# A change to a kernel

A Trainium2 kernel in Tile. Each change is traced through the code before it is run; then its result is given, and at the end why.

## The inputs

From the reference program:

~~~python
D_MODEL = 1024
BATCH = 1
SEQ = 1024
DEPTH = 2
GRID_W = 64
ROPE_THETA = 10000.0
EPS = 1e-6
NEG_INF = -1e30
Q_BLOCK = 128
MLA_HEADS = 4
MLA_Q_RANK = 192
MLA_KV_RANK = 128
MLA_NOPE_DIM = 64
MLA_ROPE_DIM = 32
MLA_V_DIM = 64
DIFF_HEADS = 4
DIFF_QK_DIM = 32
DIFF_V_DIM = 64
SWA_Q_HEADS = 4
SWA_KV_HEADS = 2
SWA_GROUP = SWA_Q_HEADS // SWA_KV_HEADS
SWA_HEAD_DIM = 64
WINDOW = 128
SWA_BLOCK = 128
NA_HEADS = 4
NA_HEAD_DIM = 64
NA_ROWS_MAX = 8
NA_COLS = 16
D_FF = 4 * D_MODEL
A_OUT = MLA_HEADS * MLA_V_DIM
B_OUT = DIFF_HEADS * DIFF_V_DIM
C_OUT = SWA_Q_HEADS * SWA_HEAD_DIM
D_OUT = NA_HEADS * NA_HEAD_DIM
MIX_WIDTH = A_OUT + B_OUT + C_OUT + D_OUT
IN_COLS = sum(IN_SPLIT_WIDTHS)
kernel_name = 'hybrid_parallel_head_group_encoder'
_drawn_inputs = setup_inputs
def setup_inputs(seed: int = 0) -> dict:
    key = jax.random.key(seed)
    ks = jax.random.split(key, 24)
    f32 = jnp.float32
    L = DEPTH
    def nrm(k, shape, scale):
        return jax.random.normal(k, shape, f32) * scale
    def gain(k, shape):
        return 1.0 + 0.05 * jax.random.normal(k, shape, f32)
    return {
        'x': nrm(ks[0], (BATCH, SEQ, D_MODEL), 1.0),
        'norm1_g': gain(ks[1], (L, D_MODEL)),
        'w_in': nrm(ks[2], (L, D_MODEL, IN_COLS), D_MODEL ** -0.5),
        'mla_q_norm_g': gain(ks[3], (L, MLA_Q_RANK)),
        'mla_w_uq': nrm(ks[4], (L, MLA_Q_RANK, MLA_HEADS * (MLA_NOPE_DIM + MLA_ROPE_DIM)), MLA_Q_RANK ** -0.5),
        'mla_kv_norm_g': gain(ks[5], (L, MLA_KV_RANK)),
        'mla_w_uk': nrm(ks[6], (L, MLA_KV_RANK, MLA_HEADS * MLA_NOPE_DIM), MLA_KV_RANK ** -0.5),
        'mla_w_uv': nrm(ks[7], (L, MLA_KV_RANK, MLA_HEADS * MLA_V_DIM), MLA_KV_RANK ** -0.5),
        'diff_lambda_q1': nrm(ks[8], (L, DIFF_QK_DIM), 0.1),
        'diff_lambda_k1': nrm(ks[9], (L, DIFF_QK_DIM), 0.1),
        'diff_lambda_q2': nrm(ks[10], (L, DIFF_QK_DIM), 0.1),
        'diff_lambda_k2': nrm(ks[11], (L, DIFF_QK_DIM), 0.1),
        'diff_subln_g': gain(ks[12], (L, DIFF_V_DIM)),
        'swa_sinks': nrm(ks[13], (L, SWA_Q_HEADS), 0.5),
        'na_rpb': nrm(ks[14], (L, NA_HEADS, 2 * NA_ROWS_MAX - 1, 2 * NA_COLS - 1), 0.1),
        'out_g_mla': gain(ks[15], (L, A_OUT)),
        'out_g_swa': gain(ks[16], (L, C_OUT)),
        'out_g_na': gain(ks[17], (L, D_OUT)),
        'w_out': nrm(ks[18], (L, MIX_WIDTH, D_MODEL), MIX_WIDTH ** -0.5),
        'norm2_g': gain(ks[19], (L, D_MODEL)),
        'w_up': nrm(ks[20], (L, D_MODEL, D_FF), D_MODEL ** -0.5),
        'w_down': nrm(ks[21], (L, D_FF, D_MODEL), D_FF ** -0.5),
        'final_norm_g': gain(ks[22], (D_MODEL,)),
    }
def setup_inputs(seed=0):
    import zlib
    import numpy as np
    out = dict(_drawn_inputs(seed))
    spreads = {}
    factors = {'mla_q_norm_g': 3.214,
     'diff_lambda_q1': 3.061,
     'diff_lambda_k1': 3.862,
     'diff_subln_g': 3.44,
     'swa_sinks': 8.0,
     'out_g_mla': 3.482,
     'out_g_swa': 3.324,
     'out_g_na': 3.584}
    for name, (base, spread) in spreads.items():
        noise = np.random.default_rng([zlib.crc32(name.encode()), seed]).standard_normal(out[name].shape)
        drawn = base * np.exp(spread * noise) if base else spread * noise
        out[name] = __import__('jax').numpy.asarray(drawn.astype(out[name].dtype))
    for name, factor in factors.items():
        out[name] = (out[name] * factor).astype(out[name].dtype)
    return out
~~~

## The kernel

This version passes the check below. Parts that the changes do not touch are left out, as marked.

~~~python
# ... lines 1 to 5 stand in the diff
from concourse import mybir
F = mybir.dt.float32
R = mybir.dt.float32r
I32 = mybir.dt.int32
AF = mybir.ActivationFunctionType
ALU = mybir.AluOpType
AX = mybir.AxisListType.X
P = 128
S = 1024
DM = 1024
DFF = 4096
EPS = 1e-6
NEG = -1e30
C_CQ, C_CKV, C_KR = 0, 192, 320
C_BQ, C_BK, C_BV = 352, 608, 864
C_CQ2, C_CK, C_CV = 1120, 1376, 1504
C_DQ, C_DK, C_DV = 1632, 1888, 2144
def host_constants():
# ... lines 24 to 33 left out
    c32, s32 = tables(32)
# ... lines 35 to 37 left out
    swa = np.zeros((P, 3, P), np.float32)
# ... lines 39 to 43 left out
    na = np.full((P, 6, P), NEG, np.float32)
# ... lines 45 to 47 left out
    ):
        na[:, slot][np.broadcast_to(ok, (P, P))] = 0.0
    return {
        "c32": c32, "s32": s32, "c64": c64, "s64": s64, "swa": swa, "na": na,
        "ident": np.eye(P, dtype=np.float32),
    }
# ... lines 54 to 60 stand in the diff
        self.big = pool(name="big", bufs=16)
# ... lines 62 to 83 stand in the diff
        (eng or self.nc.vector).tensor_tensor(out=out, in0=a, in1=b, op=op)
    def split(self, hi, lo, src, scale=None, eng=None):
        nc = self.nc
        if scale is None:
# ... lines 88 to 97 stand in the diff
        wh = self.wp.tile([P, nk, cols], R, tag="wh", name="wh")
        wl = self.wp.tile([P, nk, cols], R, tag="wl", name="wl")
        if view is None:
            self.split(wh[:rows], wl[:rows], st[:rows], eng=self.nc.gpsimd)
        else:
            for o, i in view(st[:rows]):
                self.split(o(wh[:rows]), o(wl[:rows]), i, eng=self.nc.gpsimd)
        return wh, wl
    def wcols(self, w, c0, m=P, view=None):
        out = []
        for c in range(2):
            src = w[c * 512:(c + 1) * 512, c0:c0 + m].rearrange("(k p) m -> p k m", p=P)
            wh, wl = self.weights(src, 4, m, view)
            out += [(wh[:, k], wl[:, k]) for k in range(4)]
        return out
    def product(self, ps, ws, xs, n0, n=512):
        mm = self.nc.tensor.matmul
        last = len(ws) - 1
        for k, ((wh, wl), (xh, xl)) in enumerate(zip(ws, xs)):
            sl = slice(n0, n0 + n)
            mm(ps, wh, xh[:, sl], start=k == 0, stop=False)
            mm(ps, wh, xl[:, sl], start=False, stop=False)
            mm(ps, wl, xh[:, sl], start=False, stop=k == last)
    def rsqrt_cols(self, ms):
        nc = self.nc
        n = ms.shape[1]
        r = self.cp.tile([P, n], F, tag="rs_r", name="rs_r")
        t = self.cp.tile([P, n], F, tag="rs_t", name="rs_t")
        nc.vector.tensor_scalar(r.bitcast(I32), ms.bitcast(I32), -0.5, 1597463007.0, ALU.mult, ALU.add)
        for _ in range(3):
            nc.vector.scalar_tensor_tensor(out=t, in0=r, scalar=-0.5, in1=r, op0=ALU.mult, op1=ALU.mult)
            self.tt(t, t, ms)
            nc.vector.scalar_tensor_tensor(out=r, in0=t, scalar=1.5, in1=r, op0=ALU.add, op1=ALU.mult)
        return r
    def rstd_cols(self, sqs, count, rhs):
        nc = self.nc
        g = rhs.shape[1]
        ps = self.tr_ps([P, 8 * g])
        for t in range(8):
            for i, (sq, rows) in enumerate(sqs):
                nc.tensor.matmul(ps[:, t * g:(t + 1) * g], sq[:rows, t * P:(t + 1) * P], rhs[:rows],
                                 start=i == 0, stop=i == len(sqs) - 1)
        ms = self.cp.tile([P, 8 * g], F, tag="ms", name="ms")
        nc.vector.tensor_scalar(ms, ps, 1.0 / count, EPS, ALU.mult, ALU.add)
        return self.rsqrt_cols(ms)
    def rows_of(self, col):
        n = col.shape[1]
        ps = self.tr_ps([n, P])
        self.nc.tensor.transpose(ps, col, self.ident)
        sb = self.cp.tile([n, P], F, tag="rows", name="rows")
        self.nc.vector.tensor_copy(sb, ps)
        dr = self.dram.tile([n, P], F, tag="rows", bufs=4, name="drows")
        self.store(dr, sb)
        return dr
    def spread(self, dst, rows, j=0, g=1):
        src = rows.rearrange("(t g) p -> g t p", g=g)[j]
        n = dst.shape[0]
        self.load(dst.rearrange("p (t q) -> p t q", t=8), src.partition_broadcast(n))
    def setup(self):
# ... lines 157 to 159 left out
        self.ones = self.const.tile([P, 2], F, name="ones")
# ... lines 161 to 165 left out
        self.rb = self.const.tile([P, S], F, name="rb")
        self.zero = self.const.tile([P, 512], R, name="zero")
        nc.vector.memset(self.zero.bitcast(F), 0.0)
        L = self.layers
# ... lines 170 to 176 left out
        self.gout = {n: cols("out_g_" + n, 2) for n in ("mla", "swa", "na")}
        self.gkv = cols("mla_kv_norm_g", 1)
        self.gq = self.const.tile([P, L, 2], F, name="g_q")
        self.gsub = self.const.tile([P, L], F, name="g_sub")
# ... lines 181 to 212 left out
    def load_x(self, pool, g, rb, tile):
        nc = self.nc
        self.x = [self.xp.tile([P, S], F, tag="x", name=f"x{k}") for k in range(8)]
        xs = [(tile(f"xh{k}"), tile(f"xl{k}")) for k in range(8)]
        ms = self.cp.tile([P, 8], F, tag="ms", name="ms")
        for half in range(2):
            tok = []
            for t in range(4):
# ... lines 221 to 223 left out
                sq = pool.tile([P, DM], F, tag="sq", bufs=1, name="sq")
# ... lines 225 to 240 left out
    def squares(self, pool, tiles):
        acc = None
        for x in tiles:
            s = pool.tile([P, S], F, tag="sq", bufs=2, name="sq")
# ... lines 245 to 254 left out
    def normed(self, pool, g, rb, tile):
        xs = []
        for k in range(8):
            h, l = tile(f"xh{k}"), tile(f"xl{k}")
            self.split(h, l, self.x[k], scale=g[:, k:k + 1])
            xs.append((h, l))
        acc = self.squares(pool, self.x)
        r = self.rstd_cols([(acc, P)], DM, self.ones[:, 0:1])
        self.spread(rb, self.rows_of(r))
        return xs
# ... lines 265 to 272 stand in the diff
        for k in range(8):
            self.store(saved[k], self.x[k])
# ... lines 275 to 328 stand in the diff
        while live:
            for s, n in list(live):
                for _ in range(n):
                    if next(s, None) is None:
                        live.remove((s, n))
                        break
    def table(self, name, rb):
        out = []
        for n in "cs":
            t = self.pp.tile([P, S], F, tag="tab" + n, bufs=1, name="tab" + n)
            self.load(t, self.d[n + name])
            self.tt(t, t, rb)
            out.append(t)
        return out
    def part(self, dt=F):
        return self.pp.tile([P, 512], dt, tag="part", bufs=6, name="part")
# ... lines 345 to 349 left out
    def emit_parts(self, src, dst, rows=slice(0, P)):
        h, l = self.part(R), self.part(R)
        self.split(h[rows], l[rows], src, eng=self.nc.gpsimd)
# ... lines 353 to 365 left out
        sl = slice(n * 512, n * 512 + 512)
# ... lines 367 to 373 left out
    def proj_rope(self, w_in, c0, xs, tabs, g, f, dst, scale):
        ws = self.wcols(w_in, c0, view=self.rope_view(g, f))
        for n in range(2):
            ps = self.mm_ps()
            self.product(ps, ws, xs, n * 512)
            self.rope_out(ps, n, tabs, dst, scale)
    def halves(self, ws, xs, rb, grid, scale=None):
# ... lines 381 to 388 left out
        ys = [self.part(), self.part()]
# ... lines 390 to 398 left out
    def proj_grid(self, ws, xs, rb, dst, scale):
        for n, y in self.halves(ws, xs, rb, True):
            sl = slice(n * 512, n * 512 + 512)
            if scale is not None:
                self.nc.gpsimd.tensor_scalar(y, y, scale, None, ALU.mult)
            self.emit_parts(y, [(dst[0][:, sl], dst[1][:, sl], slice(0, P))])
    def proj_v(self, ws, xs, rb, dst, grid=False):
        nc = self.nc
        for n, y in self.halves(ws, xs, rb, grid):
            ps = self.mm_ps()
            for k in range(4):
                nc.tensor.transpose(ps[:, k * P:(k + 1) * P], y[:, k * P:(k + 1) * P], self.ident)
            src = ps.rearrange("p (k h d) -> p k h d", k=4, h=2)
            for j in range(2):
                v = self.part(R).rearrange("p (k h e) -> p k h e", k=2, h=2)
                s = src[:, 2 * j:2 * j + 2]
                nc.scalar.activation(v[..., 0:64], s, AF.Copy)
                self.tt(v[..., 64:128], s, v.bitcast(F)[..., 0:64], ALU.subtract)
# ... lines 417 to 427 stand in the diff
            rows = slice(c * 512, c * 512 + 512)
            v = lambda a, b: w_in[rows, a:b].rearrange("(k p) m -> p k m", p=P)
            nc.gpsimd.memset(st, 0.0)
            self.load(st[:, :, 0:64], v(128, 192))
            self.load(st[:, :, 64:80], v(C_KR, C_KR + 16))
            self.load(st[:, :, 96:112], v(C_KR + 16, C_KR + 32))
            wh = self.wp.tile([P, 4, P], R, tag="wh", name="wh")
            wl = self.wp.tile([P, 4, P], R, tag="wl", name="wl")
# ... lines 436 to 448 stand in the diff
            self.tt(y[64:80], y[64:80], t2[64:80], ALU.add)
            self.tt(y[96:112], y[96:112], t2[96:112], ALU.subtract)
# ... lines 451 to 487 stand in the diff
            st = self.wp.tile([P, 2, n], F, tag="ws", bufs=2, name="ws")
            for i, (r0, r1) in enumerate(((0, 128), (128, 192))):
                self.load(st[:r1 - r0, i].rearrange("p (h e) -> p h e", h=h1 - h0), uq[r0:r1, h0:h1, e0:e1])
            wh = self.wp.tile([P, 2, n], R, tag="wh", name="wh")
            wl = self.wp.tile([P, 2, n], R, tag="wl", name="wl")
            for i, r in enumerate((128, 64)):
# ... lines 494 to 496 left out
                else:
                    for o, s in view(sv):
                        self.split(o(hv), o(lv), s, eng=nc.gpsimd)
            return [(wh[:, 0], wl[:, 0]), (wh[:64, 1], wl[:64, 1])]
        ws = uq_tile(0, 4, 64, 96, self.rope_view(4, 16))
        for n in range(2):
# ... lines 503 to 518 stand in the diff
            self.emit_parts(y, [(dst[0][:, sl], dst[1][:, sl], slice(0, P))])
    def stack(self, dt=R):
# ... lines 521 to 528 stand in the diff
        r = self.col("rz", 8)
        self.nc.vector.reciprocal(r, z)
        self.spread(dst, self.rows_of(r))
    def rz_tile(self):
        return self.ap.tile([P, S], F, tag="rz", bufs=2, name="rz")
    def ypair(self):
        return self.ap.tile([P, S], F, tag="y", bufs=2, name="y")
    def scores(self, passes, qt, ps):
        for n in range(2):
            for i, (q, k) in enumerate(passes):
                self.nc.tensor.matmul(ps[:, n * 512:(n + 1) * 512], q[:, qt * P:(qt + 1) * P],
                                      k[:, n * 512:(n + 1) * 512], start=i == 0, stop=i == len(passes) - 1)
# ... lines 541 to 547 stand in the diff
        nc = self.nc
        for j in range(4):
            t = self.tr_ps()
            for k in range(2):
# ... lines 552 to 559 stand in the diff
                sl = slice(k * 256, k * 256 + 256)
                nc.tensor.matmul(pv[:, n0:n0 + 256], v[:, kt], h[:, sl], start=kt == 0, stop=False)
                nc.tensor.matmul(pv[:, n0:n0 + 256], v[:, kt], lo[:, sl], start=False, stop=kt == 7)
    def dense(self, heads):
# ... lines 564 to 573 stand in the diff
        for head in heads:
            tile_probs, v, y, j, done = head()
            for g in range(4):
                probs = [tile_probs(g * 2 + i) for i in range(2)]
# ... lines 578 to 587 left out
    def attn_b(self, l, t, qb, kb, vb, out):
        nc = self.nc
        pair = {}
        def head(h2):
            if h2 == 0:
                pair["y"], pair["rz"] = self.ypair(), self.rz_tile()
            y, rz = pair["y"], pair["rz"]
            qk = []
            for c in range(2):
# ... lines 597 to 599 left out
                for i, (a, b) in enumerate(((0, 0), (0, 1), (1, 0))):
                    self.load(qf[i * 32:(i + 1) * 32], qb[a, t, :, g])
                    self.load(kf[i * 32:(i + 1) * 32], kb[b, t, :, g])
                qk.append([(q[0:96], k[0:96])])
            v = self.vtile(vb[2 * t + h2])
            z = [self.col("z0", 8), self.col("z1", 8)]
# ... lines 606 to 612 stand in the diff
                nc.vector.reciprocal(c, z[1][:, qt:qt + 1])
                nc.vector.tensor_scalar(c, c, z[0][:, qt:qt + 1], self.nlam[:, l:l + 1], ALU.mult, ALU.mult)
                nc.vector.scalar_tensor_tensor(out=ps[0], in0=ps[1], scalar=c, in1=ps[0],
                                               op0=ALU.mult, op1=ALU.add)
# ... lines 617 to 620 left out
        yield from self.dense([lambda h2=h2: head(h2) for h2 in range(2)])
        y, rz = pair["y"], pair["rz"]
        self.tt(y, y, rz, eng=nc.gpsimd)
        sq = self.rz_tile()
        nc.scalar.activation(sq, y, AF.Square)
        r = self.rows_of(self.rstd_cols([(sq, P)], 64, self.pairs))
        rb = self.rz_tile()
# ... lines 628 to 635 stand in the diff
            t, h2 = divmod(h, 2)
            if h2 == 0:
                out.append((self.ypair(), self.rz_tile()))
            y, rz = out[t]
            tl = []
            for nope, rope in (((qn[0, t], qr[0, :, h])), (kn[0, t], krd[0]),
                               (qn[1, t], qr[1, :, h]), (kn[1, t], krd[1])):
                s = self.stack()
                self.load(s.bitcast(F)[0:64], nope[h2 * 64:(h2 + 1) * 64])
                self.load(s.bitcast(F)[64:96], rope)
                tl.append(s[0:96])
            qh, kh, ql, kl = tl
            passes = [(qh, kh), (qh, kl), (ql, kh)]
# ... lines 649 to 655 stand in the diff
                self.denominators(z, rz[h2 * 64:(h2 + 1) * 64])
                if h2:
# ... lines 658 to 664 stand in the diff
        tiles = {}
        def score(i):
# ... lines 667 to 673 stand in the diff
            finish(ps[:, :w], tiles[i][:, s0 * P:s0 * P + w], i)
        def parts(kb):
            t = self.tr_ps()
            i0, i1 = max(kb - 1, 0), min(kb + 1, 7)
            for i in range(i0, i1 + 1):
# ... lines 679 to 686 stand in the diff
            h, l, i0, i1 = part
            q0, q1 = max(i0, half * 4), min(i1, half * 4 + 3) + 1
            src = slice((q0 - i0) * P, (q1 - i0) * P)
            dst = pv[:, (q0 - half * 4) * P:(q1 - half * 4) * P]
            mm(dst, v[:, kb], h[:, src], start=False, stop=False)
            mm(dst, v[:, kb], l[:, src], start=False, stop=kb == 4 + 3 * half)
        score(0)
        yield True
        pv = self.zeroed()
        held = []
        for kb in range(8):
            if kb < 7:
                score(kb + 1)
            part = parts(kb)
            if kb in (3, 4):
                held.append(part)
            if kb <= 4:
                apply(pv, 0, kb, part)
# ... lines 705 to 736 stand in the diff
                    self.load(rel[r * 8:(r + 1) * 8], self.rp[l][:, h, 15 - r:31 - r])
                rv = rel.rearrange("p r (s c) -> p s r c", s=3)
                for a in range(2):
                    bv = bias[:, 3 * a:3 * a + 3].rearrange("p s (r c) -> p s r c", c=8)
                    self.tt(bv, bv, rv, ALU.add, nc.gpsimd)
                kk, qs = self.stack(), self.stack()
                rows = slice(h2 * 64, (h2 + 1) * 64)
# ... lines 744 to 748 left out
                def finish(ps, p, i):
                    b0 = {0: 4, 7: 3}.get(i, 0)
                    w = ps.shape[1]
                    nm = self.col("nb")
                    nc.vector.tensor_tensor_reduce(
                        out=p, in0=ps, in1=bias[:, b0:b0 + w // P].rearrange("p a b -> p (a b)"),
                        scale=-1.0, scalar=3e38, op0=ALU.add, op1=ALU.min, accum_out=nm)
# ... lines 756 to 777 stand in the diff
                for i in range(2):
                    self.load(qs.bitcast(F)[i * 64:(i + 1) * 64], qc[i, kv, :, g])
                z, es = self.col("z0", 8), self.col("z1", 8)
                sink = self.sink[:, l, h:h + 1]
                def finish(ps, p, i):
                    w = ps.shape[1]
                    s0 = 1 if i == 0 else 0
                    m, nm = self.col("mx"), self.col("nb")
                    nc.vector.tensor_tensor_reduce(
                        out=p, in0=ps, in1=mask[:, s0:s0 + w // P].rearrange("p a b -> p (a b)"),
                        scale=1.0, scalar=-3e38, op0=ALU.add, op1=ALU.max, accum_out=m)
                    nc.vector.tensor_scalar(nm, m, sink, -1.0, ALU.max, ALU.mult)
                    nc.scalar.activation(p, p, AF.Exp, bias=nm, accum_out=z[:, i:i + 1])
                    nc.scalar.activation(es[:, i:i + 1], sink, AF.Exp, bias=nm)
                yield from self.banded(qs, qs[0:64], kk, kl[0:64], v, y, g, finish)
                self.tt(z, z, es, ALU.add)
# ... lines 794 to 807 stand in the diff
            self.nc.scalar.activation(s, y, AF.Square)
            if acc is None:
                acc = s
            else:
                self.tt(acc, acc, s, ALU.add)
        rb = tile()
        self.spread(rb, self.rows_of(self.rstd_cols([(acc, P)], 256, self.ones[:, 0:1])))
        for t, y in enumerate(ys):
# ... lines 816 to 822 stand in the diff
                acts = []
                for f in range(4):
                    ws = self.wcols(d["w_up"][l], (g * 4 + f) * P)
                    h = self.big_tile(R, "ah")
                    lo = self.big_tile(R, "al")
# ... lines 828 to 839 left out
                for m in range(8):
                    src = d["w_down"][l][g * 512:(g + 1) * 512, m * P:(m + 1) * P]
                    wh, wl = self.weights(src.rearrange("(k p) m -> p k m", p=P), 4, P)
                    ws = [(wh[:, k], wl[:, k]) for k in range(4)]
                    for n in range(2):
                        ps = self.mm_ps()
                        self.product(ps, ws, acts, n * 512)
                        sl = slice(n * 512, n * 512 + 512)
# ... lines 848 to 854 stand in the diff
                nc.scalar.activation(self.x[k], self.x[k], AF.Copy, scale=self.gfin[:, k:k + 1])
            for t in range(8):
                o = fp.tile([P, DM], F, tag="o", bufs=2, name="o")
                for n in range(2):
                    ps = self.mm_ps()
# ... lines 860 to 895 left out
~~~

## The check

Each version is built for the chip and then run in the instruction-level simulator with its race detector on. The run must end, and the outputs must be finite and agree with the reference within bounds. A version can fail by a data race, a semaphore race, a deadlock, NaN or inf, wrong values, a read of memory that it has not written, or a refusal by the build. The simulator fills memory that was never written with NaN and refuses most reads of bytes that still belong to an earlier tile. Tile gives a tile its slot at its first write; tiles of one tag take their slots in the order in which the code first writes them, while other ready work may be reordered; a deadlock over slots is found when the kernel is built. The race detector takes semaphore waits and drains, with what follows from them, as order. Queue order serves between TensorE's matmuls and transposes, except in the row-tile case below; on another engine it does not order a compute instruction's write after an earlier compute instruction's read, whatever the distance. It also counts as data races, when nothing orders them, two engines on one PSUM bank and 32-partition quadrant, reads included; two matmuls from different row tiles of one tiling mode into one bank and quadrant; and two Pool instructions in which different Q7 cores both read or both write the same 16 partitions, the cores being counted from each operand's start partition. A wait on an engine's compute instruction covers its earlier compute instructions. Most reads of SBUF or PSUM bytes last written under another tensor's name are refused, padding included.

## Change 1, to the kernel above

~~~diff
--- before.py
+++ after.py
@@ -1,5 +1,6 @@
 import math
-from contextlib import ExitStack
+from contextlib import ExitStack, contextmanager
+from itertools import chain
 import numpy as np
 import concourse.bass as bass
 import concourse.tile as tile
@@ -54,7 +55,7 @@
 class Trunk:
     def __init__(self, ctx, tc, d, out, layers=2):
         self.ctx, self.tc, self.nc, self.d, self.out, self.layers = ctx, tc, tc.nc, d, out, layers
-        self.wide, self.turn = True, 0
+        self.turn, self.alone = 0, False
         pool = lambda **k: ctx.enter_context(tc.tile_pool(**k))
         self.const = pool(name="const", bufs=1)
         self.xp = pool(name="xp", bufs=8)
@@ -62,22 +63,24 @@
         self.wp = pool(name="wp", bufs=3)
         self.cp = pool(name="cols", bufs=2)
         self.dram = pool(name="dram", bufs=1, space=bass.MemoryType.DRAM)
-        self.psum = pool(name="psum", bufs=1, space=bass.MemoryType.PSUM)
     def load(self, out, in_):
         self.nc.sync.dma_start(out, in_)
     def store(self, out, in_):
         self.nc.sync.dma_start(out, in_)
+    @contextmanager
+    def banks(self, **n):
+        self.phase = getattr(self, "phase", 0) + 1
+        with self.tc.tile_pool(name=f"ps{self.phase}", bufs=1, space=bass.MemoryType.PSUM,
+                               reuse_waits="tile") as self.psum:
+            self.nbanks = n
+            yield
+    def bank(self, tag, shape=(P, 512)):
+        return self.psum.tile(list(shape), F, tag=tag, bufs=self.nbanks[tag], name=tag)
     def mm_ps(self):
         self.turn += 1
-        if self.wide and self.turn % 3:
-            return self.tr_ps()
-        return self.psum.tile([P, 512], F, tag="mm", bufs=1, name="mm")
+        return self.bank("tr" if self.alone and self.turn % 3 else "mm")
     def tr_ps(self, shape=(P, 512)):
-        return self.psum.tile(list(shape), F, tag="tr", bufs=2, name="tr")
-    def st_ps(self, shape=(P, 1024)):
-        return self.psum.tile(list(shape), F, tag="st", bufs=2, name="st", padded_shape=[P, 1024])
-    def pv_ps(self, tag="pv"):
-        return self.psum.tile([P, 512], F, tag=tag, bufs=1, name="pv")
+        return self.bank("tr", shape)
     def big_tile(self, dt, name):
         return self.big.tile([P, S], dt, tag="big", name=name)
     def tt(self, out, a, b, op=ALU.mult, eng=None):
@@ -88,10 +91,9 @@
             nc.scalar.activation(hi, src, AF.Copy)
             self.tt(lo, src, hi.bitcast(F), ALU.subtract, eng)
         else:
-            a = nc.scalar.activation(hi, src, AF.Copy, scale=scale)
-            b = nc.vector.scalar_tensor_tensor(
+            nc.scalar.activation(hi, src, AF.Copy, scale=scale)
+            nc.vector.scalar_tensor_tensor(
                 out=lo, in0=src, scalar=scale, in1=hi.bitcast(F), op0=ALU.mult, op1=ALU.subtract)
-            return a, b
     def weights(self, src, nk, cols, view=None, rows=P):
         st = self.wp.tile([P, nk, cols], F, tag="ws", bufs=2, name="ws")
         self.load(st[:rows], src)
@@ -265,8 +267,8 @@
     def attention(self, l):
         nc, tc, d = self.nc, self.tc, self.d
         rb = self.rb
-        self.wide = True
-        with tc.tile_pool(name=f"n1_{l}", bufs=1, reuse_waits="tile") as np_:
+        sbuf = lambda name: tc.tile_pool(name=f"{name}{l}", bufs=1, reuse_waits="tile")
+        with self.banks(mm=6, tr=2), sbuf("n1") as np_:
             first = self.load_x if l == 0 else self.normed
             xs = first(np_, self.g1[:, l], rb, lambda n: self.big_tile(R, n))
         saved = self.dram.tile([8, P, S], F, tag="saved", bufs=1, name="saved")
@@ -275,54 +277,79 @@
         w_in = d["w_in"][l]
         dr = lambda shape, name: self.dram.tile(shape, F, tag=name, bufs=1, name=name)
         mix = [None] * 8
-        with tc.tile_pool(name=f"att{l}", bufs=1, reuse_waits="tile") as self.ap:
-            with tc.tile_pool(name=f"proj{l}", bufs=1, reuse_waits="tile") as self.pp:
+        qb, kb, vb = dr([2, 2, 2, 4, 16, S], "qb"), dr([2, 2, 2, 4, 16, S], "kb"), dr([4, P, 8, P], "vb")
+        qd, kd, vd = dr([2, 2, P, S], "qd"), dr([2, 2, P, S], "kd"), dr([4, P, 8, P], "vd")
+        qc, kc, vc = dr([2, 2, 2, 2, 32, S], "qc"), dr([2, 2, 2, 32, S], "kc"), dr([2, P, 8, P], "vc")
+        lat, krd = dr([2, 3, P, S], "lat"), dr([2, 2, 16, S], "krd")
+        qa = dr([2, 2, P, S], "qan"), dr([2, 2, 4, 16, S], "qar")
+        ka, va = dr([2, 2, P, S], "kan"), dr([4, P, 8, P], "va")
+        def proj_b(t):
+            self.proj_rope(w_in, C_BQ + t * P, xs, tabs, 4, 16, qb[:, t], 32 ** -0.5)
+            yield True
+            self.proj_rope(w_in, C_BK + t * P, xs, tabs, 4, 16, kb[:, t], None)
+            yield True
+            self.proj_v(self.wcols(w_in, C_BV + t * P), xs, rb, vb[2 * t:2 * t + 2])
+            yield True
+        def proj_d():
+            for t in range(2):
+                self.proj_grid(self.wcols(w_in, C_DQ + t * P), xs, rb, qd[:, t], 0.125)
+                yield True
+                self.proj_grid(self.wcols(w_in, C_DK + t * P), xs, rb, kd[:, t], None)
+                yield True
+                self.proj_v(self.wcols(w_in, C_DV + t * P), xs, rb, vd[2 * t:2 * t + 2], grid=True)
+                yield True
+        def proj_c():
+            tabs = self.table("64", rb)
+            for t in range(2):
+                self.proj_rope(w_in, C_CQ2 + t * P, xs, tabs, 2, 32, qc[:, t], 0.125)
+                yield True
+            self.proj_rope(w_in, C_CK, xs, tabs, 2, 32, kc, None)
+            yield True
+            self.proj_v(self.wcols(w_in, C_CV), xs, rb, vc)
+            yield True
+        y = {}
+        with sbuf("proj") as self.pp:
+            with self.banks(mm=1, tr=2, st=2, pv=1), sbuf("attb") as self.ap:
+                self.nprob = 5
                 tabs = self.table("32", rb)
-                qb, kb = dr([2, 2, 2, 4, 16, S], "qb"), dr([2, 2, 2, 4, 16, S], "kb")
-                vb = dr([4, P, 8, P], "vb")
-                yb = []
+                self.alone = True
+                for _ in proj_b(0):
+                    pass
+                self.alone = False
+                y["b"] = []
+                rows = []
+                self.interleave(
+                    [chain.from_iterable(self.attn_b(l, t, qb, kb, vb, y["b"]) for t in range(2)),
+                     chain.from_iterable([proj_b(1), self.proj_latent(l, w_in, xs, rb, tabs, lat, krd, rows), proj_d()])],
+                    (4, 3))
+            with self.banks(mm=2, tr=2, sb=3, pv=1), sbuf("attdc") as self.lp:
+                y["d"], y["c"] = [], []
+                self.interleave([self.attn_d(l, qd, kd, vd, y["d"]), proj_c()], (7, 1))
+                self.interleave(
+                    [self.attn_c(l, qc, kc, vc, y["c"]), self.latent_up(l, lat, rows, qa, ka, va)], (4, 1))
                 for t in range(2):
-                    self.proj_rope(w_in, C_BQ + t * P, xs, tabs, 4, 16, qb[:, t], 32 ** -0.5)
-                    self.proj_rope(w_in, C_BK + t * P, xs, tabs, 4, 16, kb[:, t], None)
-                    self.proj_v(self.wcols(w_in, C_BV + t * P), xs, rb, vb[2 * t:2 * t + 2])
-                    self.wide = False
-                    for _ in self.attn_b(l, t, qb, kb, vb, yb):
-                        pass
-                lat, krd = dr([3, P, S], "lat"), dr([2, 2, 16, S], "krd")
-                self.proj_latent(w_in, xs, rb, tabs, lat, krd)
-                qd, kd = dr([2, 2, P, S], "qd"), dr([2, 2, P, S], "kd")
-                vd = dr([4, P, 8, P], "vd")
-                for t in range(2):
-                    self.proj_grid(self.wcols(w_in, C_DQ + t * P), xs, rb, qd[:, t], 0.125)
-                    self.proj_grid(self.wcols(w_in, C_DK + t * P), xs, rb, kd[:, t], None)
-                    self.proj_v(self.wcols(w_in, C_DV + t * P), xs, rb, vd[2 * t:2 * t + 2], grid=True)
-                tabs = self.table("64", rb)
-                qc, kc = dr([2, 2, 2, 2, 32, S], "qc"), dr([2, 2, 2, 32, S], "kc")
-                vc = dr([2, P, 8, P], "vc")
-                for t in range(2):
-                    self.proj_rope(w_in, C_CQ2 + t * P, xs, tabs, 2, 32, qc[:, t], 0.125)
-                self.proj_rope(w_in, C_CK, xs, tabs, 2, 32, kc, None)
-                self.proj_v(self.wcols(w_in, C_CV), xs, rb, vc)
-                qa, ka, va = self.latent_up(l, lat)
-                for t in range(2):
-                    mix[2 + t] = self.mixed(yb[t], None, self.gsub[:, l:l + 1])
-            with tc.tile_pool(name=f"late{l}", bufs=1, reuse_waits="tile") as self.lp:
-                streams = [self.attn_a(l, qa, ka, krd, va, mix), self.attn_dc(l, qd, kd, vd, qc, kc, vc, mix)]
-                self.interleave(streams, (1, 4))
-                a, b = self.mix_done
-                with tc.issue_after(a.ins), tc.issue_after(b.ins):
-                    self.mix_group(mix, 0, self.last_a, self.gout["mla"][:, l], self.rz_tile)
-        self.wide = True
-        for m in range(8):
-            x = self.xp.tile([P, S], F, tag="x", name=f"x{m}")
-            self.load(x, saved[m])
-            ws = self.wcols(d["w_out"][l], m * P)
-            for n in range(2):
-                ps = self.mm_ps()
-                self.product(ps, ws, mix, n * 512)
-                sl = slice(n * 512, n * 512 + 512)
-                self.tt(x[:, sl], ps, x[:, sl], ALU.add)
-            self.x[m] = x
+                    yt = self.lp.tile([P, S], F, tag="mt", bufs=3, name="mt")
+                    self.load(yt, y["b"][t])
+                    mix[2 + t] = self.mixed(yt, None, self.gsub[:, l:l + 1])
+                self.mix_group(mix, 6, y["d"], self.gout["na"][:, l], self.lp)
+                self.mix_group(mix, 4, y["c"], self.gout["swa"][:, l], self.lp)
+        with self.banks(tr=3, st=2, pv=1), sbuf("atta") as self.ap:
+            self.nprob = 7
+            y["a"] = []
+            for _ in self.attn_a(l, qa, ka, krd, va, y["a"]):
+                pass
+            self.mix_group(mix, 0, y["a"], self.gout["mla"][:, l], self.ap)
+        with self.banks(mm=8):
+            for m in range(8):
+                x = self.xp.tile([P, S], F, tag="x", name=f"x{m}")
+                self.load(x, saved[m])
+                ws = self.wcols(d["w_out"][l], m * P)
+                for n in range(2):
+                    ps = self.mm_ps()
+                    self.product(ps, ws, mix, n * 512)
+                    sl = slice(n * 512, n * 512 + 512)
+                    self.tt(x[:, sl], ps, x[:, sl], ALU.add)
+                self.x[m] = x
     @staticmethod
     def interleave(streams, counts):
         live = list(zip(streams, counts))
@@ -417,11 +444,28 @@
                 k0 = n * 4 + 2 * j
                 for h in range(2):
                     self.store(dst[h][:, k0:k0 + 2], v.bitcast(F)[:, :, h])
-    def proj_latent(self, w_in, xs, rb, tabs, lat, krd):
-        nc = self.nc
-        for i, c0 in ((0, C_CQ), (2, C_CKV)):
+    def latent_parts(self, y, g, rows, n, dst, squares):
+        nc = self.nc
+        sl = slice(n * 512, n * 512 + 512)
+        sq = self.part()
+        nc.scalar.activation(sq[:rows], y[:rows], AF.Square)
+        ps = self.tr_ps([P, 4])
+        for t in range(4):
+            nc.tensor.matmul(ps[:, t:t + 1], sq[:rows, t * P:(t + 1) * P], self.ones[:rows, 0:1],
+                             start=True, stop=True)
+        nc.vector.tensor_copy(squares[:, n * 4:n * 4 + 4], ps)
+        h, lo = self.part(R), self.part(R)
+        self.split(h[:rows], lo[:rows], y[:rows], scale=g[:rows])
+        self.store(dst[0, :rows, sl], h.bitcast(F)[:rows])
+        self.store(dst[1, :rows, sl], lo.bitcast(F)[:rows])
+    def proj_latent(self, l, w_in, xs, rb, tabs, lat, krd, rows_out):
+        nc = self.nc
+        squares = {}
+        for i, c0, g in ((0, C_CQ, self.gq[:, l, 0:1]), (2, C_CKV, self.gkv[:, l])):
+            squares[i] = self.col("sq%d" % i, 8)
             for n, y in self.halves(self.wcols(w_in, c0), xs, rb, False):
-                self.store(lat[i][:, n * 512:n * 512 + 512], y)
+                self.latent_parts(y, g, P, n, lat[:, i], squares[i])
+            yield True
         ws = []
         for c in range(2):
             st = self.wp.tile([P, 4, P], F, tag="ws", bufs=2, name="ws")
@@ -436,13 +480,14 @@
             self.split(wh, wl, st, eng=nc.gpsimd)
             ws += [(wh[:, k], wl[:, k]) for k in range(4)]
         c, s = tabs
+        squares[1] = self.col("sq1", 8)
         for n in range(2):
             ps = self.mm_ps()
             self.product(ps, ws, xs, n * 512)
             sl = slice(n * 512, n * 512 + 512)
             y, t2 = self.part(), self.part()
             self.tt(y[0:64], ps[0:64], rb[0:64, sl])
-            self.store(lat[1, 0:64, sl], y[0:64])
+            self.latent_parts(y, self.gq[:, l, 1:2], 64, n, lat[:, 1], squares[1])
             self.tt(y[64:112], ps[64:112], c[64:112, sl])
             self.tt(t2[64:80], ps[96:112], s[96:112, sl])
             self.tt(t2[96:112], ps[64:80], s[64:80, sl])
@@ -451,37 +496,28 @@
             self.emit_parts(y[64:112], [
                 (krd[0, 0][:, sl], krd[1, 0][:, sl], slice(64, 80)),
                 (krd[0, 1][:, sl], krd[1, 1][:, sl], slice(96, 112))], slice(64, 112))
-    def latent_up(self, l, lat):
+        q, k = squares[0], squares[2]
+        self.tt(q, q, squares[1], ALU.add)
+        for m, count in ((q, 192), (k, 128)):
+            nc.vector.tensor_scalar(m, m, 1.0 / count, EPS, ALU.mult, ALU.add)
+            rows_out.append(self.rows_of(self.rsqrt_cols(m)))
+        yield True
+    def latent_up(self, l, lat, rows, qa, ka, va):
         nc, d = self.nc, self.d
-        dr = lambda shape, name: self.dram.tile(shape, F, tag=name, bufs=1, name=name)
-        raw = []
-        for i, rows in ((0, P), (1, 64), (2, P)):
-            t = self.big_tile(F, f"lat{i}")
-            self.load(t[:rows], lat[i, :rows])
-            raw.append((t, rows))
-        sq = []
-        for t, rows in raw:
-            s = self.big_tile(F, "latsq")
-            nc.scalar.activation(s[:rows], t[:rows], AF.Square)
-            sq.append((s, rows))
+        parts = []
+        for i, r in ((0, P), (1, 64), (2, P)):
+            p = []
+            for j in range(2):
+                t = self.big_tile(R, "latp")
+                self.load(t.bitcast(F)[:r], lat[j, i, :r])
+                p.append(t[:r])
+            parts.append(tuple(p))
         rq, rkv = self.big_tile(F, "rq"), self.big_tile(F, "rkv")
-        self.spread(rq, self.rows_of(self.rstd_cols(sq[0:2], 192, self.ones[:, 0:1])))
-        self.spread(rkv, self.rows_of(self.rstd_cols(sq[2:3], 128, self.ones[:, 0:1])))
-        parts = []
-        for (t, rows), g in zip(raw, (self.gq[:, l, 0:1], self.gq[:, l, 1:2], self.gkv[:, l])):
-            h, lo = self.big_tile(R, "lath"), self.big_tile(R, "latl")
-            self.split(h[:rows], lo[:rows], t[:rows], scale=g[:rows])
-            parts.append((h[:rows], lo[:rows]))
-        tabs = []
-        for n in ("c32", "s32"):
-            t = self.big_tile(F, "tab" + n)
-            self.load(t, d[n])
-            self.tt(t, t, rq)
-            tabs.append(t)
+        self.spread(rq, rows[0])
+        self.spread(rkv, rows[1])
+        tabs = self.table("32", rq)
         scale = 96 ** -0.5
-        qn, qr = dr([2, 2, P, S], "qan"), dr([2, 2, 4, 16, S], "qar")
-        kn = dr([2, 2, P, S], "kan")
-        va = dr([4, P, 8, P], "va")
+        (qn, qr), kn = qa, ka
         uq = d["mla_w_uq"][l].rearrange("r (h e) -> r h e", h=4)
         def uq_tile(h0, h1, e0, e1, view=None):
             n = (h1 - h0) * (e1 - e0)
@@ -503,16 +539,19 @@
             ps = self.mm_ps()
             self.product(ps, ws, parts[0:2], n * 512)
             self.rope_out(ps, n, tabs, qr, scale)
+        yield True
         for t in range(2):
             ws = uq_tile(2 * t, 2 * t + 2, 0, 64)
             self.plain(ws, parts[0:2], rq, qn[:, t], scale)
+            yield True
             src = d["mla_w_uk"][l][:, t * P:(t + 1) * P].rearrange("r (o m) -> r o m", o=1)
             wh, wl = self.weights(src, 1, P)
             self.plain([(wh[:, 0], wl[:, 0])], parts[2:3], rkv, kn[:, t], None)
+            yield True
             src = d["mla_w_uv"][l][:, t * P:(t + 1) * P].rearrange("r (o m) -> r o m", o=1)
             wh, wl = self.weights(src, 1, P)
             self.proj_v([(wh[:, 0], wl[:, 0])], parts[2:3], rkv, va[2 * t:2 * t + 2])
-        return (qn, qr), kn, va
+            yield True
     def plain(self, ws, xs, rb, dst, scale):
         for n, y in self.halves(ws, xs, rb, False, scale):
             sl = slice(n * 512, n * 512 + 512)
@@ -521,8 +560,8 @@
         return self.xp.tile([P, S], dt, tag="x", name="stack")
     def col(self, tag, n=1):
         return self.cp.tile([P, n], F, tag=tag, bufs=4, name=tag)
-    def pv_out(self, pv, y, j, sl):
-        t = self.ap.tile([64, 512], F, tag="pvt", bufs=1, name="pvt")
+    def pv_out(self, pool, pv, y, j, sl):
+        t = pool.tile([64, 512], F, tag="pvt", bufs=1, name="pvt")
         self.nc.scalar.activation(t, pv[64:128], AF.Copy)
         self.tt(y[j * 64:(j + 1) * 64, sl], pv[0:64], t, ALU.add)
     def denominators(self, z, dst):
@@ -541,7 +580,7 @@
     def softmax(self, ps, z):
         nm = self.col("nm")
         self.nc.vector.tensor_reduce(out=nm, in_=ps, axis=AX, op=ALU.max, negate=True)
-        p = self.ap.tile([P, S], F, tag="p", bufs=5, name="p")
+        p = self.ap.tile([P, S], F, tag="p", bufs=self.nprob, name="p")
         self.nc.scalar.activation(p, ps, AF.Exp, bias=nm, accum_out=z)
         return p
     def weighted(self, probs, v, pv, n0):
@@ -552,8 +591,8 @@
                 for i, p in enumerate(probs):
                     nc.tensor.transpose(t[:, k * 256 + i * P:k * 256 + (i + 1) * P],
                                         p[:, (j * 2 + k) * P:(j * 2 + k + 1) * P], self.ident)
-            h = self.ap.tile([P, 512], R, tag="pth", bufs=3, name="pth")
-            lo = self.ap.tile([P, 512], R, tag="ptl", bufs=3, name="ptl")
+            h = self.ap.tile([P, 512], R, tag="pth", bufs=self.nprob - 2, name="pth")
+            lo = self.ap.tile([P, 512], R, tag="ptl", bufs=self.nprob - 2, name="ptl")
             self.split(h, lo, t)
             for k in range(2):
                 kt = j * 2 + k
@@ -564,10 +603,10 @@
         def back(job):
             probs, g, v, y, j, done = job
             if g % 2 == 0:
-                self.pv = self.pv_ps()
+                self.pv = self.bank("pv")
             self.weighted(probs, v, self.pv, (g % 2) * 256)
             if g % 2:
-                self.pv_out(self.pv, y, j, slice(g // 2 * 512, g // 2 * 512 + 512))
+                self.pv_out(self.ap, self.pv, y, j, slice(g // 2 * 512, g // 2 * 512 + 512))
             if g == 3:
                 done()
         job = None
@@ -606,7 +645,7 @@
             def probs(qt):
                 ps = []
                 for c in range(2):
-                    s = self.st_ps()
+                    s = self.bank("st", (P, 1024))
                     self.scores(qk[c], qt, s)
                     ps.append(self.softmax(s, z[c][:, qt:qt + 1]))
                 c = self.col("cb")
@@ -628,8 +667,10 @@
         for h2 in range(2):
             self.spread(rb[h2 * 64:(h2 + 1) * 64], r, h2, 2)
         self.tt(y, y, rb, eng=nc.gpsimd)
-        out.append(y)
-    def attn_a(self, l, qa, kn, krd, va, mix):
+        kept = self.dram.tile([P, S], F, tag="yb", bufs=2, name="yb")
+        self.store(kept, y)
+        out.append(kept)
+    def attn_a(self, l, qa, kn, krd, va, ys):
         qn, qr = qa
         out = []
         def head(h):
@@ -649,7 +690,7 @@
             v = self.vtile(va[h])
             z = self.col("za", 8)
             def probs(qt):
-                s = self.st_ps()
+                s = self.bank("st", (P, 1024))
                 self.scores(passes, qt, s)
                 return self.softmax(s, z[:, qt:qt + 1])
             def done():
@@ -658,7 +699,7 @@
                     self.tt(y, y, rz, eng=self.nc.gpsimd)
             return probs, v, y, h2, done
         yield from self.dense([lambda h=h: head(h) for h in range(4)])
-        self.last_a = [y for y, _ in out]
+        ys += [y for y, _ in out]
     def banded(self, qs, qhi, kk, kl, v, y, j, finish):
         nc = self.nc
         mm = nc.tensor.matmul
@@ -667,7 +708,7 @@
             lo, hi = max(i - 1, 0), min(i + 1, 7)
             ks = slice(lo * P, (hi + 1) * P)
             s0, w = lo - i + 1, (hi - lo + 1) * P
-            ps = self.st_ps([P, 512])
+            ps = self.bank("sb")
             mm(ps[:, :w], qs[:, i * P:(i + 1) * P], kk[:, ks], start=True, stop=False)
             mm(ps[:, :w], qhi[:, i * P:(i + 1) * P], kl[:, ks], start=False, stop=True)
             tiles[i] = self.lp.tile([P, 384], F, tag="pband", bufs=6, name="pband")
@@ -679,8 +720,8 @@
                 nc.tensor.transpose(t[:, (i - i0) * P:(i - i0 + 1) * P],
                                     tiles[i][:, (kb - i + 1) * P:(kb - i + 2) * P], self.ident)
             w = (i1 - i0 + 1) * P
-            h = self.lp.tile([P, 384], R, tag="bth", bufs=3, name="bth")
-            l = self.lp.tile([P, 384], R, tag="btl", bufs=3, name="btl")
+            h = self.lp.tile([P, 384], R, tag="bth", bufs=4, name="bth")
+            l = self.lp.tile([P, 384], R, tag="btl", bufs=4, name="btl")
             self.split(h[:, :w], l[:, :w], t[:, :w])
             return h, l, i0, i1
         def apply(pv, half, kb, part):
@@ -705,32 +746,31 @@
             else:
                 apply(pv, 1, kb, part)
             if kb == 4:
-                self.pv_out(pv, y, j, slice(0, 512))
+                self.pv_out(self.lp, pv, y, j, slice(0, 512))
                 pv = self.zeroed()
                 for i, p in enumerate(held):
                     apply(pv, 1, 3 + i, p)
             yield True
-        self.pv_out(pv, y, j, slice(512, 1024))
+        self.pv_out(self.lp, pv, y, j, slice(512, 1024))
     def zeroed(self):
-        pv = self.pv_ps("mm")
+        pv = self.bank("pv")
         self.nc.tensor.matmul(pv, self.zero[:, 0:P], self.zero, start=True, stop=False)
         return pv
     def vband(self, src):
-        v = self.lp.tile([P, 8, P], R, tag="vband", bufs=1, name="vband")
+        v = self.lp.tile([P, 8, P], R, tag="vband", bufs=2, name="vband")
         self.load(v.bitcast(F), src)
         return v
-    def tmp(self):
-        return self.big_tile(F, "tmp")
-    def attn_dc(self, l, qd, kd, vd, qc, kc, vc, mix):
-        nc = self.nc
-        ys = []
+    def ytile(self, tag, bufs=2):
+        return self.lp.tile([P, S], F, tag=tag, bufs=bufs, name=tag)
+    def attn_d(self, l, qd, kd, vd, ys):
+        nc = self.nc
         for t in range(2):
-            y, rz = self.tmp(), self.tmp()
+            y, rz = self.ytile("yr"), self.ytile("rz")
             kl = self.stack()
             self.load(kl.bitcast(F), kd[1, t])
             for h2 in range(2):
                 h = 2 * t + h2
-                bias = self.lp.tile([P, 6, P], F, tag="bias", bufs=1, name="bias")
+                bias = self.lp.tile([P, 6, P], F, tag="bias", bufs=2, name="bias")
                 self.load(bias, self.d["na"])
                 rel = self.lp.tile([P, 16, 24], F, tag="rel", bufs=1, name="rel")
                 for r in range(16):
@@ -756,22 +796,22 @@
                     nc.scalar.activation(p, p, AF.Exp, bias=nm, scale=-1.0, accum_out=z[:, i:i + 1])
                 yield from self.banded(qs, qs[rows], kk, kl[rows], v, y, h2, finish)
                 self.denominators(z, rz[h2 * 64:(h2 + 1) * 64])
-            yo = self.tmp()
+            yo = self.ytile("yo")
             self.tt(yo.rearrange("p (r b c) -> p b r c", r=16, b=8),
                     y.rearrange("p (b r c) -> p b r c", b=8, r=16),
                     rz.rearrange("p (b r c) -> p b r c", b=8, r=16), eng=nc.gpsimd)
             ys.append(yo)
-        self.mix_group(mix, 6, ys, self.gout["na"][:, l], self.tmp)
-        mask = self.lp.tile([P, 6, P], F, tag="bias", bufs=1, name="mask")[:, 0:3]
+    def attn_c(self, l, qc, kc, vc, ys):
+        nc = self.nc
+        mask = self.lp.tile([P, 6, P], F, tag="bias", bufs=2, name="mask")[:, 0:3]
         self.load(mask, self.d["swa"])
-        ys = []
         for kv in range(2):
             kk, kl = self.stack(), self.stack()
             for i in range(2):
                 self.load(kk.bitcast(F)[i * 64:(i + 1) * 64], kc[0, :, kv])
             self.load(kl.bitcast(F)[0:64], kc[1, :, kv])
             v = self.vband(vc[kv])
-            y, rz = self.tmp(), self.tmp()
+            y, rz = self.ytile("yr"), self.ytile("rz")
             for g in range(2):
                 h = kv * 2 + g
                 qs = self.stack()
@@ -794,14 +834,14 @@
                 self.denominators(z, rz[g * 64:(g + 1) * 64])
             self.tt(y, y, rz, eng=nc.gpsimd)
             ys.append(y)
-        self.mix_group(mix, 4, ys, self.gout["swa"][:, l], self.tmp)
     def mixed(self, y, rb, g):
         if rb is not None:
             self.tt(y, y, rb, eng=self.nc.gpsimd)
         h, l = self.big_tile(R, "mixh"), self.big_tile(R, "mixl")
-        self.mix_done = self.split(h, l, y, scale=g)
+        self.split(h, l, y, scale=g)
         return h, l
-    def mix_group(self, mix, k0, ys, g, tile):
+    def mix_group(self, mix, k0, ys, g, pool):
+        tile = lambda: pool.tile([P, S], F, tag="mt", bufs=3, name="mt")
         acc = None
         for y in ys:
             s = tile()
@@ -816,7 +856,7 @@
             mix[k0 + t] = self.mixed(y, rb, g[:, t:t + 1])
     def mlp(self, l):
         nc, tc, d = self.nc, self.tc, self.d
-        with tc.tile_pool(name=f"mlp{l}", bufs=1, reuse_waits="tile") as mp:
+        with self.banks(mm=6, tr=2), tc.tile_pool(name=f"mlp{l}", bufs=1, reuse_waits="tile") as mp:
             rb = self.rb
             xs = self.normed(mp, self.g2[:, l], rb, lambda n: mp.tile([P, S], R, tag=n, name=n))
             for g in range(8):
@@ -848,7 +888,7 @@
                         self.tt(self.x[m][:, sl], ps, self.x[m][:, sl], ALU.add)
     def finish(self):
         nc = self.nc
-        with self.tc.tile_pool(name="fin", bufs=1, reuse_waits="tile") as fp:
+        with self.banks(mm=6, tr=2), self.tc.tile_pool(name="fin", bufs=1, reuse_waits="tile") as fp:
             acc = self.squares(fp, self.x)
             r = self.rstd_cols([(acc, P)], DM, self.ones[:, 0:1])
             for k in range(8):
~~~

### Trace

1. The hunks in order.
 - Imports gain `contextmanager` and `chain`.
 - `__init__` drops the global PSUM pool and sets `turn` and `alone`.
 - `banks`, `bank`, `mm_ps` and `tr_ps` take PSUM per phase. `split` returns nothing.
 - `attention`: the DRAM tiles move up, and generators `proj_b`, `proj_d` and `proj_c` appear. There are phases `attb`, `attdc` and `atta`, then a bank-only phase for `w_out`.
 - `latent_parts`/`proj_latent`: latent squares and splits are made early. `lat` becomes [2,3,P,S], with new cols `sq0..sq2`.
 - `latent_up`: loads six `latp` tiles, takes `rows`, and uses `self.table`.
 - `pv_out` takes a pool. `p`, `pth` and `ptl` are sized by `nprob`.
 - `attn_b` stores `yb` to DRAM. `attn_a` fills `ys`.
 - `banded`: scores use `sb`, `bth`/`btl` have 4 buffers, `zeroed` uses `pv`, and `vband` has 2.
 - `attn_d`/`attn_c`: tags `yr`, `rz` and `yo` (2 each), and `bias` has 2.
 - `mix_group` uses tag `mt` with 3. `mlp` and `finish` open `banks(mm=6, tr=2)`.

2. PSUM counts. First phase: 6+2 = 8. `attb`: mm 1, tr 2, two `st` of 4096 bytes (4 banks), pv 1, total 8. `attdc`: 2+2+3+1 = 8. `atta`: 3+4+1 = 8. The output phase has 8. `mm_ps` is not called by the printed `attn_a` path, so a missing `mm` key does no harm there. `alone` is True only around `proj_b(0)`, where `tr` exists. The eight-bank total holds in each phase.

3. Does `attn_b` for t=1 read `qb[:, 1]` before its writes are traced? The first round takes 4 steps of `attn_b`, then 3 of the second chain, which are exactly the three `yield True` of `proj_b(1)`. The yield in `dense` is on a line left out. Per-group yields would give 8 for t=0, which matches the counts: 16 steps by 4 against 12 by 3. On that count t=1 starts after `proj_b(1)`.

4. `proj_c` runs beside `attn_d`, and `attn_c` starts after that `interleave` returns. The reads of `qc`, `kc` and `vc` therefore follow their writes. `proj_d` is drained before `attdc`. `rows` has both entries before `latent_up` indexes `rows[0]` and `rows[1]`.

5. Latent values. For n=0 and 1, the four matmuls write columns 0..3 of a `tr` tile with `start=True`. That clears bits but not data, as the Trainium skill's PSUM page states, so earlier columns survive. The copy fills columns 0:4, then 4:8. `q` is `sq0+sq1` over 192, and `k` is over 128. The split stores `y*g` parts at `lat[0/1, i]`, and loads take 128, 64 and 128 rows, all written. The order of scaling matches the removed code.

6. Slots in `big`. `xs` holds 16 until `proj_c` ends. Then `latp` 6 plus `rq`, `rkv` make 8. The mix pairs take 4 for B, 4 for D, 4 for C and 4 for A, total 16, exactly the pool. `attn_d` no longer takes `big`, so it cannot block the release of `xs`.

7. DRAM `rows` is declared with `bufs=4`, and two latent rows are still read in `attdc`. Could this close a cycle? Their readers are the spreads into `rq` and `rkv`, which need only `big` slots freed by the projections. No reader waits on a later `attn_d` row. `yr` and `yo` each hold two live tiles. `mt` has at most three: two squares and `rb`. `part` needs are transient. No slot cycle follows.

8. SBUF in `attdc`, per partition. Outer pools: `xp` 8×4096 = 32768; `big` 16×4096 = 65536; `wp` is `ws` 2×2048 plus `wh`, `wl` 3×2048 each = 16384. Sum: 114688.

9. `sbuf("proj")` is still open around `attdc`. `tabc` and `tabs` take 8192, and `part` takes 6×2048 = 12288. Sum: 20480, running 135168.

10. The `attdc` pool:
 - `pvt` 2048 (64 rows still reserve the bytes on all partitions)
 - `pband` 6×1536 = 9216
 - `bth` and `btl` 2×4×1536 = 12288
 - `vband` 2×4096 = 8192
 - `bias` 2×3072 = 6144
 - `rel` 16×24×4 = 1536
 - `yr`, `rz`, `yo` 3×8192 = 24576
 - `mt` 3×4096 = 12288
 The sum is 76288, running 211456.

11. Constants that are printed: `rb` 4096 and `zero` 2048, giving 217600. The `rows` column tile adds 1024, giving 218624. Gains, the identity and the column tags come on top. The Trainium skill's SBUF page gives 224 KiB active less 16 KiB of descriptor scratch, about 208 KiB, which is 212992 bytes. The floor is over by 5632 bytes.

12. Could the old peak contradict that limit? Before, the late phase held 114688, then the `att` pool: `p` 20480, `pth`/`ptl` 12288, `pvt` 2048, `y` 8192, `rz` 8192, sum 51200. The `late` pool added `pband` 9216, `bth`/`btl` 9216, `vband` 4096, `bias` 3072, `rel` 1536, sum 27136. With `rb`, `zero` and `rows` that is 200192. The value tile, whose allocation is left out, and small constants bring it nearer 208 KiB but leave it able to fit. The passing code is consistent with the limit.

13. The other phases. `attb` has 114688+20480+51200+7168 = 193536 plus value tiles, which leaves room. `atta` has `p` 28672, `pth`/`ptl` 20480, `pvt` 2048, `y`/`rz` 16384 and `mt` 12288, sum 79872. With outer pools and 7168 that is 201728 plus value tiles. Only `attdc` passes the limit on printed lines alone.

14. Weighing. Trace order, PSUM and slot lifetimes show no failure. The certain-looking fault is space: `attdc` stacks doubled band buffers, six 4 KiB output tiles and three `mt` tiles on a still-open `proj` pool. It would be met during the build, before any instruction runs. The doubt is whether the builder reserves the whole 16 KiB scratch. The forecast is a refusal for lack of SBUF space.

Verdict before the run: the build refuses it (chance of passing: 33 in 100).

### Result

The version was refused by the build.

~~~text
ValueError: Not enough space for pool "attdc0" with 74.5 kb per partition, max_allocated=0 in MemoryType.SB. There was 65.0625 kb per partition left
  Pool allocated at kernel.py:325
  line 932, in kernel: with tile.TileContext(nc) as tc, ExitStack() as ctx:
~~~

## Trying a fix

Steps 8 to 11 found this: step 10's 76288 bytes are exactly the refused 74.5 kb for `attdc0`, against 65.0625 kb left. The repair must free 9.4375 kb. Shortening `mt`, `rz`, `bth` and `btl` frees 11 kb; `mt` also relieves `atta`.

~~~diff
--- before.py
+++ after.py
@@ -329,5 +329,5 @@
                     [self.attn_c(l, qc, kc, vc, y["c"]), self.latent_up(l, lat, rows, qa, ka, va)], (4, 1))
                 for t in range(2):
-                    yt = self.lp.tile([P, S], F, tag="mt", bufs=3, name="mt")
+                    yt = self.lp.tile([P, S], F, tag="mt", bufs=2, name="mt")
                     self.load(yt, y["b"][t])
                     mix[2 + t] = self.mixed(yt, None, self.gsub[:, l:l + 1])
@@ -721,6 +721,6 @@
                                     tiles[i][:, (kb - i + 1) * P:(kb - i + 2) * P], self.ident)
             w = (i1 - i0 + 1) * P
-            h = self.lp.tile([P, 384], R, tag="bth", bufs=4, name="bth")
-            l = self.lp.tile([P, 384], R, tag="btl", bufs=4, name="btl")
+            h = self.lp.tile([P, 384], R, tag="bth", bufs=3, name="bth")
+            l = self.lp.tile([P, 384], R, tag="btl", bufs=3, name="btl")
             self.split(h[:, :w], l[:, :w], t[:, :w])
             return h, l, i0, i1
@@ -766,5 +766,5 @@
         nc = self.nc
         for t in range(2):
-            y, rz = self.ytile("yr"), self.ytile("rz")
+            y, rz = self.ytile("yr"), self.ytile("rz", 1)
             kl = self.stack()
             self.load(kl.bitcast(F), kd[1, t])
@@ -812,5 +812,5 @@
             self.load(kl.bitcast(F)[0:64], kc[1, :, kv])
             v = self.vband(vc[kv])
-            y, rz = self.ytile("yr"), self.ytile("rz")
+            y, rz = self.ytile("yr"), self.ytile("rz", 1)
             for g in range(2):
                 h = kv * 2 + g
@@ -842,5 +842,5 @@
         return h, l
     def mix_group(self, mix, k0, ys, g, pool):
-        tile = lambda: pool.tile([P, S], F, tag="mt", bufs=3, name="mt")
+        tile = lambda: pool.tile([P, S], F, tag="mt", bufs=2, name="mt")
         acc = None
         for y in ys:
~~~

`attdc0` falls to 63.5 kb. Each `rz` is finished before the next is written; two `mt` tiles hold both squares, and `rb` takes a freed one. Three band buffers served before, with two held. `atta` falls to 74 kb plus any left-out value tiles, against about 85 kb with `proj` closed. The risk is a race or slot cycle in the new interleaving that the refusal hid. Chance of passing: 77 in 100.

The patched version passed the check.

The run confirms that `attdc0` at 63.5 kb fits and that the shorter tags bring no race or slot deadlock; the patched version was not run on a chip. The patch cures the space fault. It gives up the change's second `rz`, third `mt` and fourth `bth`/`btl` buffers, and with them possible overlap. No run tested a hunk alone. The `mt` cut in `atta` is not proven necessary, since its value tiles are left out.

## Why change 1 failed

A pool must fit in the SBUF that the pools still open around it leave. The rule comes from the message, and the Trainium skill's SBUF page gives the roughly 208 KiB that all of them share. Before the change, `proj` was closed before the `late` pool opened, and that pool had single `vband` and `bias` buffers and took its output tiles from `big`.

On a chip. The build refuses this version, so no program exists and nothing reaches a chip.

The trace in hindsight. The forecast was right, and for the real cause. Step 10 decided it, with steps 8, 9 and 11 for what lies outside the pool. Step 11's floor of 5632 bytes over is 4032 short of the true excess of 9664; the difference is likely the gains, the identity, the column tags and other tiles not counted. The doubt in step 14 over the 16 KiB scratch is likely settled: with about 212,800 bytes usable, about 146,200 lie outside the pool, close to the 142336 counted, whereas 229376 usable would need 20416 uncounted bytes. Step 3 rested on a left-out yield, and steps 12 and 13 on left-out value tiles. The run of the patched version agrees with steps 2 to 7, which found no fault in PSUM, trace order or slots, though with fewer buffers under four tags.

To carry over. When a change opens a pool, adds a tag or a buffer, or keeps another pool open longer, add up each pool that it touches in bytes together with every pool still open around it, and compare with the Trainium skill's roughly 208 KiB of usable SBUF per partition.
